# A change to a kernel

A Trainium2 kernel in raw Bass. Each change is traced through the code before it is run; then its result is given, and at the end why.

## The inputs

From the reference program:

~~~python
D_MODEL = 1024
BATCH = 1
SEQ = 512
DEPTH = 1
GLA_HEADS = 4
GLA_DK = 64
GLA_DV = 128
GLA_LOWRANK = 16
GLA_GATE_NORM = 16.0
GLA_CHUNK = 64
SWA_HEADS = 8
SWA_KV_HEADS = 2
SWA_HD = 64
WINDOW = 128
ROPE_THETA = 500000.0
ROPE_DIMS = SWA_HD // 4
N_GROUPS = 4
EXPERTS_PER_GROUP = 8
TOP_K_IN_GROUP = 2
D_EXPERT = 256
EPS = 1e-6
GLA_WIDTH = GLA_HEADS * GLA_DV
SWA_WIDTH = SWA_HEADS * SWA_HD
MIX_WIDTH = GLA_WIDTH + SWA_WIDTH
IN_SIZES = (GLA_HEADS * GLA_DK,
            GLA_HEADS * GLA_DK,
            GLA_WIDTH,
            GLA_WIDTH,
            GLA_LOWRANK,
            SWA_WIDTH,
            SWA_KV_HEADS * SWA_HD,
            SWA_KV_HEADS * SWA_HD)
IN_WIDTH = sum(IN_SIZES)
kernel_name = "hymba_gla_swa_sink_hier_moe_adaln"
_drawn_inputs = setup_inputs
def setup_inputs(seed: int = 0) -> dict:
    key = jax.random.key(seed)
    ks = jax.random.split(key, 24)
    D, L = D_MODEL, DEPTH
    nrm = lambda k, shape, s: jax.random.normal(k, shape, jnp.float32) * s
    return {
        "x": nrm(ks[0], (BATCH, SEQ, D), 1.0),
        "c": nrm(ks[1], (BATCH, D), 1.0),
        "positions": (jnp.arange(SEQ, dtype=jnp.int32)[None, :]
                      + jax.random.randint(ks[2], (BATCH, 1), 0, 1024, dtype=jnp.int32)),
        "ada_w": nrm(ks[3], (L, D, 6 * D), D ** -0.5),
        "ada_b": nrm(ks[4], (L, 6 * D), 0.02),
        "norm_mix_g": 1.0 + nrm(ks[5], (L, D), 0.02),
        "w_in": nrm(ks[6], (L, D, IN_WIDTH), D ** -0.5),
        "gla_w_a2": nrm(ks[7], (L, GLA_LOWRANK, GLA_HEADS * GLA_DK), GLA_LOWRANK ** -0.5),
        "gla_b_a2": nrm(ks[8], (L, GLA_HEADS * GLA_DK), 0.02),
        "gla_norm_g": 1.0 + nrm(ks[9], (L, GLA_HEADS, GLA_DV), 0.02),
        "swa_sinks": nrm(ks[10], (L, SWA_HEADS), 0.5),
        "w_out": nrm(ks[11], (L, MIX_WIDTH, D), MIX_WIDTH ** -0.5),
        "norm_ffn_g": 1.0 + nrm(ks[12], (L, D), 0.02),
        "w_grp": nrm(ks[13], (L, D, N_GROUPS), D ** -0.5),
        "b_grp": nrm(ks[14], (L, N_GROUPS), 0.01),
        "w_exp": nrm(ks[15], (L, D, N_GROUPS * EXPERTS_PER_GROUP), D ** -0.5),
        "b_exp": nrm(ks[16], (L, N_GROUPS * EXPERTS_PER_GROUP), 0.01),
        "w_gate": nrm(ks[17], (L, N_GROUPS, EXPERTS_PER_GROUP, D, D_EXPERT), D ** -0.5),
        "w_up": nrm(ks[18], (L, N_GROUPS, EXPERTS_PER_GROUP, D, D_EXPERT), D ** -0.5),
        "w_down": nrm(ks[19], (L, N_GROUPS, EXPERTS_PER_GROUP, D_EXPERT, D), D_EXPERT ** -0.5),
        "final_norm_g": 1.0 + nrm(ks[20], (D,), 0.02),
    }
def setup_inputs(seed=0):
    import zlib
    import numpy as np
    out = dict(_drawn_inputs(seed))
    spreads = {}
    factors = {'gla_b_a2': 5.789,
     'gla_norm_g': 7.24,
     'swa_sinks': 17.935,
     'b_grp': 20.055,
     'b_exp': 20.404,
     'final_norm_g': 9.08,
     'norm_ffn_g': 4.301}
    for name, (base, spread) in spreads.items():
        noise = np.random.default_rng([zlib.crc32(name.encode()), seed]).standard_normal(out[name].shape)
        drawn = base * np.exp(spread * noise) if base else spread * noise
        out[name] = __import__('jax').numpy.asarray(drawn.astype(out[name].dtype))
    for name, factor in factors.items():
        out[name] = (out[name] * factor).astype(out[name].dtype)
    return out
~~~

## The kernel

This version passes the check below. Parts that the changes do not touch are left out, as marked.

~~~python
from contextlib import ExitStack
import numpy as np
import concourse.bass as bass
from concourse import mybir
P = 128
SEQ, D = 512, 1024
NB = SEQ // P
KD = D // P
GH, DK, DV, RANK = 4, 64, 128, 16
CHUNK = 64
SH, SKV, HD = 8, 2, 64
ROPE = HD // 4
# ... lines 13 to 15 left out
NE = NG * EPG
F = 256
FC = F // P
# ... lines 19 to 24 left out
WIN = CSV + SKV * HD
CHUNKS = [(CA, CA + 512), (CA + 512, WIN), (CQ, CV), (CV, CG), (CG, CA)]
NCH = len(CHUNKS)
PARTS = [1, 0, 2, 4, 3, 5]
PC = 512
NPC = 2 * len(PARTS)
KH = KD // 2
TILE = 64
DEEP = SEQ // TILE - 1
ROWS = SEQ
# ... lines 35 to 42 stand in the diff
AX = mybir.AxisListType.X
def _projected(n, first, second, mods=()):
    last = n + 1 == NB
    return ([first, ("gla_decay", n), ("probs_turn", n), second, *mods, ("gla_operands", n)] +
            ([] if last else [("attn_turn", n + 1)]) + [("attn_value", n), ("gla_scores", n)] +
            ([("gate_scale", 0), ("mix_turn", 0)] if last else [("attn_score", n + 1)]) + [("gla_output", n)] +
# ... lines 49 to 70 left out
def layer_kernel(nc, x, c, positions, ada_w, ada_b, norm_mix_g, w_in, gla_w_a2, gla_b_a2, gla_norm_g,
                 swa_sinks, w_out, norm_ffn_g, w_grp, b_grp, w_exp, b_exp, w_gate, w_up, w_down,
                 final_norm_g, out):
    h_rows = nc.dram_tensor("h_rows", [2 * SEQ, D], F32, kind="Internal").ap()
    y_rows = nc.dram_tensor("y_rows", [2 * SEQ, D], F32, kind="Internal").ap()
    table = nc.dram_tensor("pair_table", [ROWS * NE, 1], I32, kind="Internal").ap()
    with ExitStack() as ctx:
        def sb(name, shape, dt=F32):
            return ctx.enter_context(nc.sbuf_tensor(name, shape, dt))
        def sem(name):
            return ctx.enter_context(nc.semaphore(name))
        CW = [hi - lo for lo, hi in CHUNKS]
        ring = sb("ring", [P, KD * WIN])
# ... lines 84 to 90 left out
        wide = sb("wide", [P, KD * D])
# ... lines 92 to 98 left out
        hreg = sb("hreg", [P, KD * SEQ])
# ... lines 100 to 116 left out
        krm = shared(2, 1536, 512).rearrange("p (h c d) -> p h c d", h=GH, c=2)
        gkT = shared(2, 2048, 256).rearrange("p (h t) -> p h t", h=2)
        aT = shared(2, 2304, 512).rearrange("p (h t) -> p h t", h=GH)
# ... lines 120 to 128 stand in the diff
        skT = sb("skT", [P, SKV, NB, P])
        lowT = sb("lowT", [32, SEQ])
        wa2 = sb("wa2", [RANK + 1, GH * DK])
        fin_g = amp_f
        gt_fh = gt_f[:, 0:D // 2]
# ... lines 134 to 154 left out
        ps = [ctx.enter_context(nc.psum_tensor(f"ps{i}", [P, 512], F32)) for i in range(8)]
# ... lines 156 to 197 left out
        squares2, mean2, rstd2, h_ready = (
            sem(n) for n in ('squares2', 'mean2', 'rstd2', 'h_ready'))
        h_st0, h_st1, h_st2, h_st3 = (
            sem(n) for n in ('h_st0', 'h_st1', 'h_st2', 'h_st3'))
        h_turned, h_col = (
            sem(n) for n in ('h_turned', 'h_col'))
        logits_ready, logits_read, pairs_marked, places_ready = (
            sem(n) for n in ('logits_ready', 'logits_read', 'pairs_marked', 'places_ready'))
        slot_ready, router_step, router_exps, table_set = (
# ... lines 207 to 218 stand in the diff
            sem(n) for n in ('scat0', 'scat1', 'scat2', 'scat3'))
        e_turned, e_tokens_dve, e_tokens_act, e_gate_up = (
            sem(n) for n in ('e_turned', 'e_tokens_dve', 'e_tokens_act', 'e_gate_up'))
        e_silu, e_act, e_act_turned, e_act_copied = (
# ... lines 223 to 231 stand in the diff
            sem(n) for n in ('y_in3', 'y1_added', 'y2_added', 'y_squared'))
        y_mean, y_rstd, ynorm, out_done = (
# ... lines 234 to 237 left out
        x_v = x.rearrange("a (b p) d -> (a b) p d", p=P)
        out_v = out.rearrange("a (b p) d -> (a b) p d", p=P)
# ... lines 240 to 252 stand in the diff
        scat = [scat0, scat1, scat2, scat3]
        hb = hreg[:, 0:2 * D].rearrange("p (a d) -> p a d", a=2)
        hcT = hreg[:, 2 * D:3 * D].rearrange("p (k t) -> p k t", k=KD)
        rt = hreg[:, 3 * D:4 * D]
        mixT = [ring[:, at_c[0] + i * D:at_c[0] + (i + 1) * D].rearrange("p (k t) -> p k t", k=KD) for i in range(2)]
        sq2t = ring[:, at_c[0] + 2 * D:at_c[0] + 3 * D]
# ... lines 259 to 268 left out
        pair_i = sb("pair_i", [P, 2 * NB], I32)
        halves = sb("halves", [P, 1])
        nths = rt[:, 924:924 + XT]
        depths = rt[:, 940:940 + DEEP]
        extra_i = rt[:, 948:949].bitcast(I32)
        xtile_i = rt[:, 950:950 + 2 * XT].bitcast(I32).rearrange("p (a n) -> p a n", a=2)
# ... lines 275 to 282 stand in the diff
        def take(n):
            EOFF[0] += n
# ... lines 285 to 291 stand in the diff
        xmask = take(XT * NE).rearrange("p (t n) -> p t n", t=XT)
        xdeep = take(DEEP * NE).rearrange("p (n m) -> p n m", n=NE)
        assert EOFF[0] <= NB * WIN
        padt = shared(1, 2048, ROWS * NE // P // 2).bitcast(I32)
        mo_t = shared(0, 3 * D, D)
        y_sb = [[ring[:, (2 * b + r) * D:(2 * b + r + 1) * D] for r in range(2)] for b in range(NB)]
# ... lines 298 to 311 left out
        def _(sp):
# ... lines 313 to 345 left out
            win(4)
            piece(11)
# ... lines 348 to 411 stand in the diff
                        .then_inc(y_in[r][b], 16)
            for b in range(NB):
# ... lines 414 to 419 left out
        def _(pool):
# ... lines 421 to 469 left out
            pool.dma_start(table.rearrange("(p a n) o -> p a (n o)", p=P, a=2),
                           padt.unsqueeze(1).broadcast_to([P, 2, ROWS * NE // P // 2])).then_inc(table_out, 16)
            for st in MIXER_ORDER:
# ... lines 473 to 476 left out
                elif st[0] == "places":
# ... lines 478 to 481 left out
                    for i in (b, NB + b):
                        pool.indirect_dma_start(
                            out=table, out_offset=bass.IndirectOffsetOnAxis(ap=slot_i[:, i:i + 1], axis=0),
                            in_=pair_i[:, i:i + 1], in_offset=None).then_inc(ids_out, 16)
                elif st == ("out_proj", 3, 0):
                    pool.wait_ge(mix_copied, 2 * NB)
                    for i in range(2):
                        pool.memset(hg[i], 0.0).then_inc(hg_init, 1)
                    pool.iota(depths, pattern=[[TILE, DEEP]], base=TILE, channel_multiplier=0, **imp)\
# ... lines 491 to 502 stand in the diff
            last_half = pool.to_reg(4 * SEQ - 1)
            def hold():
                pool.sem_inc(dma_let, 1)
            def gather(from_ids, into, done):
                pool.indirect_dma_start(out=into, out_offset=None, in_=h_rows,
                                        in_offset=bass.IndirectOffsetOnAxis(ap=from_ids, axis=0),
                                        bounds_check=last_row, oob_is_err=False).then_inc(done, 16)
            def scatter(at, src, done):
# ... lines 511 to 563 stand in the diff
        @block.scalar
        def _(act):
# ... lines 566 to 599 left out
            for st in MIXER_ORDER:
                kind = st[0]
                if kind in ("proj", "mod"):
# ... lines 603 to 610 left out
                    else:
                        i = st[1]
                        part, cols = PARTS[i // 2], slice((i % 2) * PC, (i % 2 + 1) * PC)
# ... lines 614 to 616 left out
                        if part == 5:
                            rows = slice((i % 2) * TILE, (i % 2 + 1) * TILE)
                            act.activation(gt_fh[rows, :], ps[bank_of(st)][rows, :], ACT.Copy).then_inc(turn_free, 1)
                        else:
                            act.activation(dst[:, cols], ps[bank_of(st)][:, :], ACT.Copy).then_inc(turn_free, 1)
                elif kind == "low_turn":
                    act.wait_ge(low_turned, 1)
                    act.activation(lowT[0:RANK, :], ps[7][0:RANK, :], ACT.Copy).then_inc(low_ready, 1)
# ... lines 625 to 635 left out
                elif kind == "attn_turn":
# ... lines 637 to 640 left out
                    for kv in range(SKV):
                        for half in range(2):
                            act.activation(skT[half * HD:(half + 1) * HD, kv, n, :], ps[4][kv * HD:(kv + 1) * HD, 0:P],
                                           ACT.Copy).then_inc(attn_copied, 1)
# ... lines 645 to 652 left out
                elif kind == "probs_turn":
                    n = st[1]
                    for i in range(1, 4, 2):
                        act.wait_ge(probs_turned, 4 * n + i + 1)
                        if n == 0:
                            act.activation(probsT[:, 2 * i:2 * i + 2, 1, :],
                                           ps[3 + i][:, :].rearrange("p (h c q) -> p h c q", h=2, c=2)[:, :, 1, :],
                                           ACT.Copy).then_inc(probs_copied, 1)
                        else:
                            act.activation(probsT[:, 2 * i:2 * i + 2, :, :],
                                           ps[3 + i][:, :].rearrange("p (h c q) -> p h c q", h=2, c=2),
                                           ACT.Copy).then_inc(probs_copied, 1)
# ... lines 665 to 687 left out
                elif kind == "gate":
                    b = st[1]
                    act.wait_ge(turn_free, TURN[("proj", 4, b)] + 1)
                    act.activation(proj[:, b, CG:CA], proj[:, b, CG:CA], ACT.Silu).then_inc(gate_ready, 1)
# ... lines 692 to 696 left out
                elif kind == "out_proj":
                    b, i = st[1:]
                    cols = slice(512 * i, 512 * (i + 1))
                    act.wait_ge(x1_done, 2 * b + i + 1)
                    act.activation(sq2t[:, cols], xres[:, b, cols], ACT.Square, scale=D ** -0.5,
# ... lines 702 to 707 stand in the diff
                                       ACT.Copy).then_inc(h_col, 1)
                elif kind == "gla_output":
# ... lines 710 to 713 left out
                    act.activation(osq, ps[2][:, :], ACT.Square).then_inc(gla_squared, 1)
            act.wait_ge(router_step, 1)
# ... lines 716 to 721 stand in the diff
                    .then_inc(e_tokens_act, 1)
            def silu(e, u):
                act.wait_ge(e_gate_up, e + 1)
                act.activation(sg[u % 2], ps[2 + u % 2][0:TILE, 0:F], ACT.Silu).then_inc(e_silu, 1)
            def hidden(e, u):
# ... lines 727 to 756 stand in the diff
                for i in range(2):
                    cols = slice(512 * i, 512 * (i + 1))
                    act.wait_ge(y2_added, 2 * b + i + 1)
                    act.activation(y_sb[b][0][:, cols], xres[:, b, cols], ACT.Square, scale=D ** -0.5,
                                   accum_out=ssq[:, 8 + 4 * i + b:9 + 4 * i + b]).then_inc(y_squared, 1)
        @block.vector
        def _(dve):
            links = [0]
            def link(ins):
                links[0] += 1
                ins.then_inc(chain, 1)
                dve.wait_ge(chain, links[0])
# ... lines 769 to 773 left out
            def piece(i):
# ... lines 775 to 780 left out
                for k in range(KD):
# ... lines 782 to 790 left out
                    else:
                        dve.wait_ge(ada_rows, KD * n + k - 1)
                        dve.scalar_tensor_tensor(out=to, in0=w, scalar=csil[:, k:k + 1], in1=to,
                                                 op0=ALU.mult, op1=ALU.add).then_inc(ada_rows, 1)
                dve.wait_ge(brow_in, 16 * (n + 1))
                dve.wait_ge(ada_rows, KD * n + KD - 1)
                dve.tensor_tensor(a[0:1, :], a[0:1, :], brow, ALU.add).then_inc(bias_added, 1)
                dve.wait_ge(ada_rows, KD * (n + 1))
                dve.wait_ge(bias_added, n + 1)
                dve.tensor_tensor(a, a, acc2, ALU.add).then_inc(acc_ready, 1)
            piece(0)
            dve.wait_ge(ssq_ready, NB)
            dve.tensor_scalar(ssq[:, 0:NB], ssq[:, 0:NB], 1.0 / D, EPS, ALU.mult, ALU.add).then_inc(mean1_ready, 1)
            for half in range(2):
# ... lines 805 to 814 left out
                dve.scalar_tensor_tensor(out=mcol[:, 3, cols], in0=mcol[:, 0, cols], scalar=1.0, in1=mcol[:, 2, cols],
                                         op0=ALU.add, op1=ALU.mult).then_inc(col_vec, 1)
                dve.wait_ge(col_vec, half + 1)
                for k in (4 * half, 4 * half + 2):
                    dve.wait_ge(x_turned, k + 1)
                    dve.tensor_scalar(hT[:, k, :], ps[X_BANK[k]][:, :], mcol[:, 3, k:k + 1], mcol[:, 1, k:k + 1],
                                      ALU.mult, ALU.add).then_inc(h_dve, 1)
# ... lines 822 to 836 left out
            dve.tensor_scalar(ang[:, 1, :], ang[:, 1, :], float(np.pi / 2), None, ALU.add).then_inc(ang_ready, 1)
# ... lines 838 to 850 left out
            for st in MIXER_ORDER:
# ... lines 852 to 854 left out
                elif kind == "amp":
                    dve.wait_ge(small_in, SMALL)
                    dve.wait_ge(turn_free, TURN[("mod", 7)] + 1)
                    dve.scalar_tensor_tensor(out=amp_f[:, :], in0=gt_f[:, :], scalar=1.0,
                                             in1=amp_f[:, :], op0=ALU.add, op1=ALU.mult).then_inc(amp_ready, 1)
# ... lines 860 to 946 left out
                elif kind == "gla_scores":
# ... lines 948 to 955 left out
                    for h in range(GH):
                        dve.scalar_tensor_tensor(out=state[CHUNK:P, h, :], in0=state[0:CHUNK, h, :],
                                                 scalar=dec[0:CHUNK, 2 * h:2 * h + 1], in1=kv[0:CHUNK, h, :],
                                                 op0=ALU.mult, op1=ALU.add).then_inc(gla_state, 1)
# ... lines 960 to 971 left out
                elif kind == "out_proj":
# ... lines 973 to 978 left out
                    dve.tensor_tensor(xres[:, b, cols], xres[:, b, cols], t, ALU.add).then_inc(x1_done, 1)
                elif kind == "norm2":
                    b = st[1]
                    dve.wait_ge(squares2, 2 * b + 2)
                    dve.scalar_tensor_tensor(out=ssq[:, 8 + b:9 + b], in0=ssq[:, 8 + b:9 + b], scalar=EPS,
# ... lines 984 to 990 stand in the diff
                        link(dve.scalar_tensor_tensor(out=hb[:, b % 2, cols], in0=xres[:, b, cols],
                                                      scalar=rstd[:, 8 + b:9 + b], in1=amp_f[:, cols],
                                                      op0=ALU.mult, op1=ALU.mult))
                        dve.tensor_tensor(hb[:, b % 2, cols], hb[:, b % 2, cols], sh_f[:, cols], ALU.add)\
                            .then_inc(h_ready, 1)
                elif kind == "router":
                    b = st[1]
                    dve.wait_ge(logits_ready, b + 1)
                    dve.tensor_tensor(lg[:, b, :], ps[0][:, 0:NR], br[:, :], ALU.add).then_inc(logits_read, 1)
# ... lines 1000 to 1011 left out
                    dve.tensor_tensor(cnt[:, b, :], oh1[:, b, :], oh2[:, b, :], ALU.add).then_inc(pairs_marked, 1)
                elif kind == "places":
# ... lines 1014 to 1019 left out
                    place = rt[:, 40:48].rearrange("p (r b) -> p b r", r=2)[:, b, :]
# ... lines 1021 to 1023 left out
                elif kind == "gla_output":
# ... lines 1025 to 1027 left out
                    for h in range(GH):
                        dve.scalar_tensor_tensor(out=state[0:CHUNK, h, :], in0=state[CHUNK:P, h, :],
                                                 scalar=dec[CHUNK:P, 2 * h + 1:2 * h + 2], in1=kv[CHUNK:P, h, :],
                                                 op0=ALU.mult, op1=ALU.add).then_inc(gla_state, 1)
# ... lines 1032 to 1045 left out
            dve.wait_ge(hg_init, 4)
            link(dve.tensor_tensor(xdeep, ps[2][:, 0:NE].unsqueeze(2).broadcast_to([P, NE, DEEP]),
                                   depths.unsqueeze(1).broadcast_to([P, NE, DEEP]), ALU.is_gt))
            dve.tensor_reduce(more, xdeep, AX, ALU.add).then_inc(router_step, 1)
            dve.wait_ge(router_step, 3)
            link(dve.tensor_tensor_scan(runs, ones[:, 0:NE], more, 0.0, ALU.mult, ALU.add))
            link(dve.tensor_copy(extra_i, runs[:, NE - 1:NE]))
# ... lines 1053 to 1058 stand in the diff
            link(dve.tensor_scalar(xcol[:, 3, :], xcol[:, 2, :], float(TILE * NE), float(TILE * NE),
                                   ALU.mult, ALU.add))
            link(dve.tensor_copy(xtile_i[:, 0, :], xcol[:, 0, :]))
            dve.tensor_copy(xtile_i[:, 1, :], xcol[:, 3, :]).then_inc(extra_ready, 1)
# ... lines 1063 to 1068 left out
            def turn(n, i):
                dve.wait_ge(e_turned, n + 1)
                dve.tensor_copy(heT[i][:, 0:4, :], ps[0][:, :].rearrange("p (k t) -> p k t", k=4))\
                    .then_inc(e_tokens_dve, 1)
# ... lines 1073 to 1111 stand in the diff
                for i in range(2):
                    cols = slice(512 * i, 512 * (i + 1))
                    dve.scalar_tensor_tensor(out=y1[:, cols], in0=y1[:, cols], scalar=topw[:, 0, b:b + 1],
                                             in1=xres[:, b, cols], op0=ALU.mult, op1=ALU.add).then_inc(y1_added, 1)
                for i in range(2):
# ... lines 1117 to 1120 left out
                    dve.scalar_tensor_tensor(out=xres[:, b, cols], in0=y2[:, cols], scalar=topw[:, 1, b:b + 1],
                                             in1=y1[:, cols], op0=ALU.mult, op1=ALU.add).then_inc(y2_added, 1)
            def finish(b):
                dve.wait_ge(y_squared, 2 * b + 2)
                dve.scalar_tensor_tensor(out=ssq[:, 8 + b:9 + b], in0=ssq[:, 8 + b:9 + b], scalar=EPS,
                                         in1=ssq[:, 12 + b:13 + b], op0=ALU.add, op1=ALU.add).then_inc(y_mean, 1)
# ... lines 1127 to 1139 left out
        def _(pe):
# ... lines 1141 to 1180 left out
            for st in MIXER_ORDER:
# ... lines 1182 to 1326 left out
                elif kind == "h_turn":
# ... lines 1328 to 1331 left out
                    for i in range(2):
                        pe.wait_ge(h_ready, 2 * b + i + 1)
# ... lines 1334 to 1336 left out
                        mm.then_inc(h_turned, 1)
# ... lines 1338 to 1352 left out
                elif kind == "places":
# ... lines 1354 to 1359 left out
                    here = ps[place_bank(b)][:, 0:NE]
                    for a in range(b):
                        pe.matmul(here, ones[:, :], cnt[:, a, :], start=a == 0, stop=False)
                    pe.matmul(here, ustrict[:, :], cnt[:, b, :], start=b == 0, stop=True).then_inc(places_ready, 1)
# ... lines 1364 to 1369 left out
            def turn_tile(src, done):
                for i in range(2):
                    for k in range(4 * i, 4 * i + 4):
                        rows = src.rearrange("t (p k) -> t k p", k=KD)[:, k, :]
                        mm = pe.transpose(ps[i][:, (k % 4) * P:(k % 4 + 1) * P], rows, ident[:, :])
                mm.then_inc(done, 1)
            def gate_up(bank, w, hx, done):
                for k in range(KD):
                    pe.matmul(ps[bank][0:TILE, 0:F], hx[:, k, :], wg_sb[w][:, k, :], start=k == 0, stop=k == KD - 1)
                    mm = pe.matmul(ps[bank][TILE:P, 0:F], hx[:, k, :], wu_sb[w][:, k, :], start=k == 0,
                                   stop=k == KD - 1)
                mm.then_inc(done, 1)
            def turn_hidden(bank, a, done):
                for f in range(FC):
                    mm = pe.transpose(ps[bank][:, f * TILE:(f + 1) * TILE], a[:, f * P:(f + 1) * P],
                                      ident[0:TILE, 0:TILE])
                mm.then_inc(done, 1)
            def down_tile(bank, w, a, done):
                for f in range(FC):
                    for i in range(2):
# ... lines 1390 to 1452 stand in the diff
def kernel(**inputs):
    import concourse.bacc as bacc
# ... lines 1455 to 1465 left out
~~~

## The check

Each version is built for the chip and then run in the instruction-level simulator with its race detector on. The run must end, and the outputs must be finite and agree with the reference within bounds. A version can fail by a data race, a semaphore race, a deadlock, NaN or inf, wrong values, a read of memory that it has not written, or a refusal by the build. The simulator fills memory that was never written with NaN and refuses most reads of bytes that still belong to an earlier tile.

## Change 1, to the kernel above

~~~diff
--- before.py
+++ after.py
@@ -35,8 +35,10 @@
 XT = 2 * SEQ // TILE - 1
 PAD = 8192
 BIG = 1.0e30
-SLOTS = 4
-NP = NE // 2
+SLOTS = 5
+OUTS = 4
+NT = NE + 1
+NP = (NT + 1) // 2
 F32, I32, U32 = mybir.dt.float32, mybir.dt.int32, mybir.dt.uint32
 ALU = mybir.AluOpType
 ACT = mybir.ActivationFunctionType
@@ -120,9 +122,9 @@
         state = shared(2, 2816, 512).rearrange("p (h v) -> p h v", h=GH)
         kdec = shared(2, 3328, 256)
         osq = shared(2, 3584, 512)
-        gt_a = sb("gt_a", [P, D])
+        early = sb("early", [P, 2 * D])
+        gt_a, sh_f = early[:, 0:D], early[:, D:2 * D]
         amp_f = sb("amp_f", [P, D])
-        sh_f = sb("sh_f", [P, D])
         gt_f = sb("gt_f", [P, D])
         gla_g = sb("gla_g", [P, GH * DV])
         sqT = sb("sqT", [P, 4, P])
@@ -207,12 +209,12 @@
             sem(n) for n in ('slot_ready', 'router_step', 'router_exps', 'table_set'))
         table_out, ids_out, tab_in, extra_ready = (
             sem(n) for n in ('table_out', 'ids_out', 'tab_in', 'extra_ready'))
-        w_in0, w_in1, w_in2, w_in3 = (
-            sem(n) for n in ('w_in0', 'w_in1', 'w_in2', 'w_in3'))
-        wd_in0, wd_in1, wd_in2, wd_in3 = (
-            sem(n) for n in ('wd_in0', 'wd_in1', 'wd_in2', 'wd_in3'))
-        hg_init, ids_ready, idx_ready, pair_ready = (
-            sem(n) for n in ('hg_init', 'ids_ready', 'idx_ready', 'pair_ready'))
+        w_in0, w_in1, w_in2, w_in3, w_in4 = (
+            sem(n) for n in ('w_in0', 'w_in1', 'w_in2', 'w_in3', 'w_in4'))
+        wd_in0, wd_in1, wd_in2, wd_in3, wd_in4 = (
+            sem(n) for n in ('wd_in0', 'wd_in1', 'wd_in2', 'wd_in3', 'wd_in4'))
+        hg_init, ids_ready, xids_in, xidx_ready = (
+            sem(n) for n in ('hg_init', 'ids_ready', 'xids_in', 'xidx_ready'))
         dma_let, gath0, gath1 = (
             sem(n) for n in ('dma_let', 'gath0', 'gath1'))
         scat0, scat1, scat2, scat3 = (
@@ -223,9 +225,8 @@
             sem(n) for n in ('e_silu', 'e_act', 'e_act_turned', 'e_act_copied'))
         e_down, e_out = (
             sem(n) for n in ('e_down', 'e_out'))
-        ov_ids, ov_idx, ov_free, ov_done = (
-            sem(n) for n in ('ov_ids', 'ov_idx', 'ov_free', 'ov_done'))
-        pe_let = sem('pe_let')
+        ov_free, ov_done, pe_let = (
+            sem(n) for n in ('ov_free', 'ov_done', 'pe_let'))
         fg_in, y_in0, y_in1, y_in2 = (
             sem(n) for n in ('fg_in', 'y_in0', 'y_in1', 'y_in2'))
         y_in3, y1_added, y2_added, y_squared = (
@@ -240,13 +241,15 @@
         gate_v = w_gate.rearrange("l g e (p k) f -> (l g e) p (k f)", k=KD)
         up_v = w_up.rearrange("l g e (p k) f -> (l g e) p (k f)", k=KD)
         down_v = w_down.rearrange("l g e (k p) d -> (l g e) p k d", p=P)
-        SLOT = 2 * KD * F + FC * D
-        slot = [ring[:, i * SLOT:(i + 1) * SLOT] for i in range(3)] + [wide[:, 0:SLOT]]
-        wg_sb = [t[:, 0:KD * F].rearrange("p (k f) -> p k f", k=KD) for t in slot]
-        wu_sb = [t[:, KD * F:2 * KD * F].rearrange("p (k f) -> p k f", k=KD) for t in slot]
-        wd_sb = [t[:, 2 * KD * F:SLOT].rearrange("p (k d) -> p k d", k=FC) for t in slot]
-        w_sem = [w_in0, w_in1, w_in2, w_in3]
-        wd_sem = [wd_in0, wd_in1, wd_in2, wd_in3]
+        PART = KD * F
+        part = [[ring[:, (3 * i + a) * PART:(3 * i + a + 1) * PART] for a in range(3)] for i in range(3)]
+        part += [[wide[:, a * PART:(a + 1) * PART] for a in range(3)]]
+        part += [[hreg[:, 0:PART], early[:, :], wide[:, 3 * PART:4 * PART]]]
+        wg_sb = [t[0].rearrange("p (k f) -> p k f", k=KD) for t in part]
+        wu_sb = [t[1].rearrange("p (k f) -> p k f", k=KD) for t in part]
+        wd_sb = [t[2].rearrange("p (k d) -> p k d", k=FC) for t in part]
+        w_sem = [w_in0, w_in1, w_in2, w_in3, w_in4]
+        wd_sem = [wd_in0, wd_in1, wd_in2, wd_in3, wd_in4]
         h_stored = [h_st0, h_st1, h_st2, h_st3]
         gath = [gath0, gath1]
         y_halves = y_rows.rearrange("r (a d) -> (r a) d", a=2)
@@ -275,8 +278,7 @@
         ids = rt[:, 640:640 + NE].bitcast(I32)
         scat_ids = rt[:, 672:672 + NE].bitcast(I32)
         gath_ids = rt[:, 704:704 + NP].bitcast(I32)
-        now = rt[:, 720:726].bitcast(I32)
-        xids = rt[:, 726:728].bitcast(I32)
+        xids = rt[:, 724:726].bitcast(I32)
         xrun = rt[:, 736:736 + 4 * NE].rearrange("p (a n) -> p a n", a=4)
         xcol = rt[:, 864:864 + 4 * XT].rearrange("p (a n) -> p a n", a=4)
         EOFF = [0]
@@ -285,7 +287,7 @@
             return pflat[:, EOFF[0] - n:EOFF[0]]
         hg = [take(D) for i in range(2)]
         heT = [take(KD * P).rearrange("p (k t) -> p k t", k=KD) for i in range(2)]
-        eo = [take(D // 2) for i in range(SLOTS)]
+        eo = [take(D // 2) for i in range(OUTS)]
         sg = [take(F)[TILE:P, :] for i in range(2)]
         eact = [take(F)[0:TILE, :] for i in range(2)]
         eactT = [take(FC * TILE).rearrange("p (c t) -> p c t", c=FC) for i in range(2)]
@@ -348,64 +350,58 @@
             sp.wait_ge(turn_ready, TURN[("mod", NPC - 1)] + 1)
             sp.dma_start(wout_sb, w_out_v).then_inc(wout_in, 16)
             def gates(e, u):
-                sp.dma_start(slot[u][:, 0:KD * F], gate_v[e]).then_inc(w_sem[u], 16)
-                sp.dma_start(slot[u][:, KD * F:2 * KD * F], up_v[e]).then_inc(w_sem[u], 16)
-            def expert(e, u):
-                gates(e, u)
+                sp.dma_start(part[u][0], gate_v[e]).then_inc(w_sem[u], 16)
+                sp.dma_start(part[u][1], up_v[e]).then_inc(w_sem[u], 16)
+            def downs(e, u):
                 sp.dma_start(wd_sb[u], down_v[e]).then_inc(wd_sem[u], 16)
-            def store_h(b):
-                sp.wait_ge(h_ready, 2 * (b + 1))
-                for r in range(2):
-                    sp.dma_start(h_rows[r * SEQ + b * P:r * SEQ + (b + 1) * P, :], hb[:, b % 2, :])\
-                        .then_inc(h_stored[b], 16)
+            def places_of(e, at, n):
+                with nc.allow_non_contiguous_dma("one id a place"):
+                    for a in range(2):
+                        sp.dma_start(xids[a * TILE:(a + 1) * TILE, 0:1],
+                                     table[bass.ds(at, TILE * NE), :]
+                                     .rearrange("(q e) o -> q (e o)", e=NE)[:, bass.ds(e, 1)]).then_inc(xids_in, 16)
             sp.wait_ge(turn_ready, len(TURN))
-            expert(0, 0)
-            store_h(0)
+            gates(0, 0)
+            downs(0, 0)
             sp.wait_ge(gate_scaled, NB)
-            expert(1, 1)
-            for b in range(1, NB):
-                store_h(b)
+            gates(1, 1)
+            downs(1, 1)
             sp.wait_ge(out_proj_done, 2 * NB)
             sp.wait_ge(squares2, 2 * NB)
             sp.wait_ge(x1_done, 2 * NB)
-            expert(2, 2)
-            sp.wait_ge(ids_out, 16 * 2 * NB)
-            for a in range(2):
-                sp.dma_start(ids[a * TILE:(a + 1) * TILE, :],
-                             table[0:TILE * NE, :].rearrange("(q e) o -> q (e o)", e=NE)).then_inc(tab_in, 16)
-            sp.wait_ge(gath[1], 16)
-            expert(3, 3)
-            def refill(j):
-                for u in range(SLOTS):
-                    e = SLOTS * j + u
-                    sp.wait_ge(e_gate_up, SLOTS * (j - 1) + u + 1)
-                    gates(e, u)
-                    sp.wait_ge(e_down, SLOTS * (j - 1) + u + 1)
-                    sp.dma_start(wd_sb[u], down_v[e]).then_inc(wd_sem[u], 16)
-            with sp.Fori(1, NE // SLOTS) as j:
-                refill(j)
+            for e in range(2, 4):
+                gates(e, e)
+                downs(e, e)
+            sp.wait_ge(h_ready, 2 * NB)
+            sp.wait_ge(h_turned, 2 * NB)
+            for b in range(NB):
+                sp.wait_ge(h_stored[b], 16)
+            gates(4, 4)
+            downs(4, 4)
             sp.wait_ge(extra_ready, 1)
+            first = sp.value_load(xtile_i[0:1, 0, 0:1], min_val=0, max_val=NE - 1)
+            first_at = sp.value_load(xtile_i[0:1, 1, 0:1], min_val=0, max_val=DEEP * TILE * NE)
+            places_of(first, first_at, 0)
+            for n in range(SLOTS, NT):
+                sp.wait_ge(e_gate_up, n - SLOTS + 1)
+                gates(n if n < NE else first, n % SLOTS)
+                sp.wait_ge(e_down, n - SLOTS + 1)
+                downs(n if n < NE else first, n % SLOTS)
             extra = sp.value_load(extra_i[0:1, 0:1], min_val=0, max_val=XT)
-            with sp.If(extra > 0):
-                sp.wait_ge(e_down, NE - SLOTS + 1)
+            with sp.If(extra > 1):
+                sp.wait_ge(e_down, NT)
                 sp.sem_inc(ov_free, 1)
-                with sp.Fori(0, extra) as m:
+                with sp.Fori(1, extra) as m:
                     e = sp.value_load(xtile_i[0:1, 0, bass.ds(m, 1)], min_val=0, max_val=NE - 1)
                     at = sp.value_load(xtile_i[0:1, 1, bass.ds(m, 1)], min_val=0, max_val=DEEP * TILE * NE)
-                    sp.wait_ge(ov_free, m + 1)
-                    sp.dma_start(slot[0][:, 0:KD * F], gate_v[e]).then_inc(w_sem[0], 16)
-                    sp.dma_start(slot[0][:, KD * F:2 * KD * F], up_v[e]).then_inc(w_sem[0], 16)
-                    sp.dma_start(wd_sb[0], down_v[e]).then_inc(wd_sem[0], 16)
-                    with nc.allow_non_contiguous_dma("one id a place"):
-                        for a in range(2):
-                            sp.dma_start(xids[a * TILE:(a + 1) * TILE, 0:1],
-                                         table[bass.ds(at, TILE * NE), :]
-                                         .rearrange("(q e) o -> q (e o)", e=NE)[:, bass.ds(e, 1)])\
-                                .then_inc(ov_ids, 16)
-                sp.wait_ge(ov_free, extra + 1)
+                    sp.wait_ge(ov_free, m + 0)
+                    gates(e, NT % SLOTS)
+                    downs(e, NT % SLOTS)
+                    places_of(e, at, m)
+                sp.wait_ge(ov_free, extra + 0)
                 sp.sem_inc(ov_done, 1)
-            for i in range(4):
-                sp.wait_ge(scat[i], 16 * (NE // 4))
+            for i in range(OUTS):
+                sp.wait_ge(scat[i], 16 * len(range(i, NT, OUTS)))
             for b in range(NB):
                 for r in range(2):
                     sp.dma_start(y_sb[b][r], y_rows[r * SEQ + b * P:r * SEQ + (b + 1) * P, :])\
@@ -491,12 +487,12 @@
                         .then_inc(hg_init, 1)
                     pool.iota(nths, pattern=[[1, XT]], base=0, channel_multiplier=0, **imp).then_inc(hg_init, 1)
             for b in range(NB):
-                pool.wait_ge(h_stored[b], 2 * 16)
+                pool.wait_ge(h_stored[b], 16)
             pool.wait_ge(hg_init, 4)
             pool.wait_ge(tab_in, 2 * 16)
             pairs = ids.rearrange("p (n a) -> p a n", a=2)
             for a in range(2):
-                pool.tensor_copy(gath_ids[a * TILE:(a + 1) * TILE, :], pairs[a * TILE:(a + 1) * TILE, a, :])\
+                pool.tensor_copy(gath_ids[a * TILE:(a + 1) * TILE, 0:NE // 2], pairs[a * TILE:(a + 1) * TILE, a, :])\
                     .then_inc(ids_ready, 1)
             pool.wait_ge(ids_ready, 2)
             last_row = pool.to_reg(2 * SEQ - 1)
@@ -511,53 +507,45 @@
                 pool.indirect_dma_start(out=y_halves, out_offset=bass.IndirectOffsetOnAxis(ap=at, axis=0),
                                         in_=src, in_offset=None, bounds_check=last_half, oob_is_err=False)\
                     .then_inc(done, 16)
-            for i in range(2):
-                gather(gath_ids[:, i:i + 1], hg[i], gath[i])
+            def gather_pair(n):
+                if n >= 2:
+                    pool.wait_ge(e_turned, n - 1)
+                if n < NE // 2:
+                    gather(gath_ids[:, n:n + 1], hg[n % 2], gath[n % 2])
+                else:
+                    pool.wait_ge(xids_in, 2 * 16)
+                    pool.tensor_scalar(xids[:, 1:2], xids[:, 0:1], 2.0, halves[:, 0:1], ALU.mult, ALU.add)\
+                        .then_inc(xidx_ready, 1)
+                    gather(xids[0:TILE, 0:1], hg[n % 2][0:TILE, :], gath[n % 2])
+            for n in range(2):
+                gather_pair(n)
             pool.tensor_scalar(scat_ids, ids, 2.0, halves[:, 0:1], ALU.mult, ALU.add).then_inc(ids_ready, 1)
+            gather_pair(2)
             pool.wait_ge(ids_ready, 3)
-            def pair_ahead(n, i):
-                there = n if isinstance(n, int) else pool.snap(n + 0)
-                pool.wait_ge(e_turned, n - 1)
-                pool.tensor_copy(now[:, 4 + i:5 + i], gath_ids[:, bass.ds(there, 1)]).then_inc(idx_ready, 1)
-                pool.wait_ge(idx_ready, n - 1)
-                hold()
-                gather(now[:, 4 + i:5 + i], hg[i], gath[i])
-            def give(e, u, j, first):
-                here = e if isinstance(e, int) else pool.snap(e + 0)
-                if not first:
-                    pool.wait_ge(scat[u], 16 * j)
-                    hold()
-                pool.tensor_copy(now[:, u:u + 1], scat_ids[:, bass.ds(here, 1)]).then_inc(pair_ready, 1)
-                pool.wait_ge(pair_ready, e + 1)
-                pool.wait_ge(e_out, e + 1)
-                hold()
-                scatter(now[:, u:u + 1], eo[u], scat[u])
-            def group(j, first=False, last=False):
-                for u in range(SLOTS):
-                    if u % 2 == 0 and not last:
-                        pair_ahead(2 * j + 2 + u // 2, u // 2)
-                    give(SLOTS * j + u, u, j, first)
-            group(0, first=True)
-            with pool.Fori(1, NE // SLOTS - 1) as j:
-                group(j)
-            group(NE // SLOTS - 1, last=True)
+            for n in range(NT):
+                if n % 2 == 0 and n // 2 + 3 < NP:
+                    gather_pair(n // 2 + 3)
+                if n == NE:
+                    pool.wait_ge(xidx_ready, 1)
+                pool.wait_ge(e_out, n + 1)
+                scatter(scat_ids[:, n:n + 1] if n < NE else xids[:, 1:2], eo[n % OUTS], scat[n % OUTS])
             pool.wait_ge(extra_ready, 1)
             extra = pool.value_load(extra_i[0:1, 0:1], min_val=0, max_val=XT)
-            with pool.If(extra > 0):
-                for i in range(4):
-                    pool.wait_ge(scat[i], 16 * (NE // 4))
-                with pool.Fori(0, extra) as m:
-                    pool.wait_ge(ov_ids, (m + 1) * 32)
+            with pool.If(extra > 1):
+                for i in range(OUTS):
+                    pool.wait_ge(scat[i], 16 * len(range(i, NT, OUTS)))
+                with pool.Fori(1, extra) as m:
+                    pool.wait_ge(xids_in, (m + 1) * 32)
                     hold()
                     pool.tensor_scalar(xids[:, 1:2], xids[:, 0:1], 2.0, halves[:, 0:1], ALU.mult, ALU.add)\
-                        .then_inc(ov_idx, 1)
-                    pool.wait_ge(ov_idx, m + 1)
+                        .then_inc(xidx_ready, 1)
+                    pool.wait_ge(xidx_ready, m + 1)
                     hold()
-                    gather(xids[0:TILE, 0:1], hg[0][0:TILE, :], gath[0])
-                    pool.wait_ge(e_out, m + NE + 1)
+                    gather(xids[0:TILE, 0:1], hg[NP % 2][0:TILE, :], gath[NP % 2])
+                    pool.wait_ge(e_out, m + NT)
                     hold()
-                    scatter(xids[:, 1:2], eo[0], scat[0])
-                    pool.wait_ge(scat[0], (m + NE // SLOTS + 1) * 16)
+                    scatter(xids[:, 1:2], eo[NT % OUTS], scat[NT % OUTS])
+                    pool.wait_ge(scat[NT % OUTS], (m + len(range(NT % OUTS, NT, OUTS))) * 16)
                     pool.sem_inc(ov_free, 1)
             for b in range(NB):
                 power(8 + b, 1, y_mean, b + 1, y_rstd)
@@ -702,6 +690,9 @@
                                    accum_out=ssq[:, 8 + 4 * i + b:9 + 4 * i + b]).then_inc(squares2, 1)
                 elif kind == "h_turn":
                     b = st[1]
+                    act.wait_ge(h_ready, 2 * (b + 1))
+                    act.dma_start(h_rows.rearrange("(r t) d -> t r d", r=2)[b * P:(b + 1) * P, :, :],
+                                  hb[:, b % 2, :].unsqueeze(1).broadcast_to([P, 2, D])).then_inc(h_stored[b], 16)
                     for i in range(2):
                         act.wait_ge(h_turned, 2 * b + i + 1)
                         act.activation(hcT[:, 4 * i:4 * i + 4, :], ps[i][:, :].rearrange("p (k t) -> p k t", k=4),
@@ -716,6 +707,10 @@
             act.activation(rt[:, 0:16], rt[:, 0:16], ACT.Exp).then_inc(router_exps, 1)
             act.wait_ge(router_step, 2)
             act.activation(rt[:, 32:36], rt[:, 32:36], ACT.Exp).then_inc(router_exps, 1)
+            act.wait_ge(ids_out, 16 * 2 * NB)
+            for a in range(2):
+                act.dma_start(ids[a * TILE:(a + 1) * TILE, :],
+                              table[0:TILE * NE, :].rearrange("(q e) o -> q (e o)", e=NE)).then_inc(tab_in, 16)
             def turn(n, i):
                 act.wait_ge(e_turned, n + 1)
                 act.activation(heT[i][:, 4:8, :], ps[1][:, :].rearrange("p (k t) -> p k t", k=4), ACT.Copy)\
@@ -727,30 +722,19 @@
                 act.wait_ge(e_act_turned, e + 1)
                 act.activation(eactT[u % 2], ps[6 + u % 2][:, 0:FC * TILE].rearrange("p (c t) -> p c t", c=FC),
                                ACT.Copy).then_inc(e_act_copied, 1)
-            def group(j, last=False):
-                for u in range(SLOTS):
-                    e = SLOTS * j + u
-                    silu(e, u)
-                    if u % 2 and not (last and u == SLOTS - 1):
-                        turn(2 * j + (u + 1) // 2, (u + 1) // 2 % 2)
-                    hidden(e, u)
             turn(0, 0)
-            group(0)
-            with act.Fori(1, NE // SLOTS - 1) as j:
-                group(j)
-            group(NE // SLOTS - 1, last=True)
+            for n in range(NT):
+                silu(n, n)
+                if n % 2 and (n + 1) // 2 < NP:
+                    turn((n + 1) // 2, (n + 1) // 2 % 2)
+                hidden(n, n)
             act.wait_ge(extra_ready, 1)
             extra = act.value_load(extra_i[0:1, 0:1], min_val=0, max_val=XT)
-            with act.If(extra > 0):
-                with act.Fori(0, extra) as m:
-                    act.wait_ge(e_turned, m + NP + 1)
-                    act.activation(heT[0][:, 4:8, 0:TILE], ps[1][:, :].rearrange("p (k t) -> p k t", k=4)[:, :, 0:TILE],
-                                   ACT.Copy).then_inc(e_tokens_act, 1)
-                    act.wait_ge(e_gate_up, m + NE + 1)
-                    act.activation(sg[0], ps[2][0:TILE, 0:F], ACT.Silu).then_inc(e_silu, 1)
-                    act.wait_ge(e_act_turned, m + NE + 1)
-                    act.activation(eactT[0], ps[6][:, 0:FC * TILE].rearrange("p (c t) -> p c t", c=FC), ACT.Copy)\
-                        .then_inc(e_act_copied, 1)
+            with act.If(extra > 1):
+                with act.Fori(1, extra) as m:
+                    turn(m + NP - 1, NP % 2)
+                    silu(m + NT - 1, NT)
+                    hidden(m + NT - 1, NT)
             act.wait_ge(h_ready, 2 * NB)
             act.dma_start(fin_g[:, :], final_norm_g.unsqueeze(0).broadcast_to([P, D])).then_inc(fg_in, 16)
             for b in range(NB):
@@ -984,7 +968,7 @@
                                              in1=ssq[:, 12 + b:13 + b], op0=ALU.add, op1=ALU.add).then_inc(mean2, 1)
                     dve.wait_ge(rstd2, b + 1)
                     if b >= 2:
-                        dve.wait_ge(h_stored[b - 2], 2 * 16)
+                        dve.wait_ge(h_stored[b - 2], 16)
                         dve.wait_ge(h_turned, 2 * (b - 1))
                     for i in range(2):
                         cols = slice(512 * i, 512 * (i + 1))
@@ -1053,6 +1037,7 @@
             link(dve.tensor_tensor(xmask, runs.unsqueeze(1).broadcast_to([P, XT, NE]),
                                    nths.unsqueeze(2).broadcast_to([P, XT, NE]), ALU.is_le))
             link(dve.tensor_reduce(xcol[:, 0, :], xmask, AX, ALU.add))
+            link(dve.tensor_scalar(xcol[:, 0, :], xcol[:, 0, :], float(NE - 1), None, ALU.min))
             link(dve.tensor_tensor(xmask, xmask, more.unsqueeze(1).broadcast_to([P, XT, NE]), ALU.mult))
             link(dve.tensor_reduce(xcol[:, 1, :], xmask, AX, ALU.add))
             link(dve.tensor_tensor(xcol[:, 2, :], nths, xcol[:, 1, :], ALU.subtract))
@@ -1073,39 +1058,26 @@
             def product(e, u):
                 dve.wait_ge(e_silu, e + 1)
                 dve.tensor_tensor(eact[u % 2], sg[u % 2], ps[2 + u % 2][TILE:P, 0:F], ALU.mult).then_inc(e_act, 1)
-            def give(e, u, j, first):
-                dve.wait_ge(e_down, e + 1)
-                if not first:
-                    dve.wait_ge(scat[u], 16 * j)
-                dve.tensor_tensor(eo[u], ps[4 + u % 2][:, :], gt_fh, ALU.mult).then_inc(e_out, 1)
-            def group(j, first=False, last=False):
-                for u in range(SLOTS):
-                    e = SLOTS * j + u
-                    product(e, u)
-                    if u % 2 and not (last and u == SLOTS - 1):
-                        turn(2 * j + (u + 1) // 2, (u + 1) // 2 % 2)
-                    if u:
-                        give(e - 1, u - 1, j, first)
-                    elif not first:
-                        give(e - 1, SLOTS - 1, j - 1, isinstance(j, int) and j == 1)
+            def give(n, i, used):
+                dve.wait_ge(e_down, n + 1)
+                if used:
+                    dve.wait_ge(scat[i], 16 * used)
+                dve.tensor_tensor(eo[i], ps[4 + n % 2][:, :], gt_fh, ALU.mult).then_inc(e_out, 1)
             turn(0, 0)
-            group(0, first=True)
-            group(1)
-            with dve.Fori(2, NE // SLOTS - 1) as j:
-                group(j)
-            group(NE // SLOTS - 1, last=True)
-            give(NE - 1, SLOTS - 1, NE // SLOTS - 1, False)
+            for n in range(NT):
+                product(n, n)
+                if n % 2 and (n + 1) // 2 < NP:
+                    turn((n + 1) // 2, (n + 1) // 2 % 2)
+                if n:
+                    give(n - 1, (n - 1) % OUTS, (n - 1) // OUTS)
+            give(NE, NE % OUTS, NE // OUTS)
             extra = dve.value_load(extra_i[0:1, 0:1], min_val=0, max_val=XT)
-            with dve.If(extra > 0):
-                with dve.Fori(0, extra) as m:
-                    dve.wait_ge(e_turned, m + NP + 1)
-                    dve.tensor_copy(heT[0][:, 0:4, 0:TILE],
-                                    ps[0][:, :].rearrange("p (k t) -> p k t", k=4)[:, :, 0:TILE])\
-                        .then_inc(e_tokens_dve, 1)
-                    dve.wait_ge(e_silu, m + NE + 1)
-                    dve.tensor_tensor(eact[0], sg[0], ps[2][TILE:P, 0:F], ALU.mult).then_inc(e_act, 1)
-                    dve.wait_ge(e_down, m + NE + 1)
-                    dve.tensor_tensor(eo[0], ps[4][:, :], gt_fh, ALU.mult).then_inc(e_out, 1)
+            with dve.If(extra > 1):
+                with dve.Fori(1, extra) as m:
+                    turn(m + NP - 1, NP % 2)
+                    product(m + NT - 1, NT)
+                    dve.wait_ge(e_down, m + NT)
+                    dve.tensor_tensor(eo[NT % OUTS], ps[4 + NT % 2][:, :], gt_fh, ALU.mult).then_inc(e_out, 1)
             def add_experts(b):
                 y1, y2 = y_sb[b]
                 dve.wait_ge(y_in[0][b], 16)
@@ -1390,63 +1362,50 @@
                         mm = pe.matmul(ps[bank][i * TILE:(i + 1) * TILE, :], a[:, f, :],
                                        wd_sb[w][:, f, 512 * i:512 * (i + 1)], start=f == 0, stop=f == FC - 1)
                 mm.then_inc(done, 1)
-            def turn(n, i, j):
-                pe.wait_ge(gath[i], 16 * (j + 1))
+            def turn(n, i, landed):
+                pe.wait_ge(gath[i], 16 * landed)
                 turn_tile(hg[i], e_turned)
-            def down(e, u, j, first):
-                pe.wait_ge(e_act_copied, e + 1)
-                pe.wait_ge(wd_sem[u], 16 * (j + 1))
-                if not (first and u < 2):
-                    pe.wait_ge(e_out, e - 1)
-                down_tile(4 + u % 2, u, eactT[u % 2], e_down)
-            def hidden(e, u):
-                pe.wait_ge(e_act, e + 1)
-                pe.sem_inc(pe_let, 1)
-                turn_hidden(6 + u % 2, eact[u % 2], e_act_turned)
-            def group(j, first=False, last=False):
-                for u in range(SLOTS):
-                    e = SLOTS * j + u
-                    if u % 2 == 0:
-                        pe.wait_ge(e_tokens_act, 2 * j + u // 2 + 1)
-                        pe.wait_ge(e_tokens_dve, 2 * j + u // 2 + 1)
-                    pe.wait_ge(w_sem[u], 32 * (j + 1))
-                    if not (first and u < 2):
-                        pe.wait_ge(e_act, e - 1)
-                    gate_up(2 + u % 2, u, heT[u // 2][:, :, (u % 2) * TILE:(u % 2 + 1) * TILE], e_gate_up)
-                    if u == 1:
-                        turn(2 * j + 1, 1, j)
-                    elif u == 3 and not last:
-                        turn(2 * j + 2, 0, j + 1)
-                    if u:
-                        down(e - 1, u - 1, j, first)
-                    elif not first:
-                        down(e - 1, SLOTS - 1, j - 1, False)
-                    hidden(e, u)
+            def down(n):
+                pe.wait_ge(e_act_copied, n + 1)
+                pe.wait_ge(wd_sem[n % SLOTS], 16 * (n // SLOTS + 1))
+                if n >= 2:
+                    pe.wait_ge(e_out, n - 1)
+                down_tile(4 + n % 2, n % SLOTS, eactT[n % 2], e_down)
             pe.wait_ge(slot_ready, NB)
             pe.wait_ge(router_step, 3)
-            turn(0, 0, 0)
-            group(0, first=True)
-            with pe.Fori(1, NE // SLOTS - 1) as j:
-                group(j)
-            group(NE // SLOTS - 1, last=True)
-            down(NE - 1, SLOTS - 1, NE // SLOTS - 1, False)
+            turn(0, 0, 1)
+            for n in range(NT):
+                if n % 2 == 0:
+                    pe.wait_ge(e_tokens_act, n // 2 + 1)
+                    pe.wait_ge(e_tokens_dve, n // 2 + 1)
+                pe.wait_ge(w_sem[n % SLOTS], 32 * (n // SLOTS + 1))
+                if n >= 2:
+                    pe.wait_ge(e_act, n - 1)
+                gate_up(2 + n % 2, n % SLOTS, heT[n // 2 % 2][:, :, (n % 2) * TILE:(n % 2 + 1) * TILE], e_gate_up)
+                if n % 2 and (n + 1) // 2 < NP:
+                    turn((n + 1) // 2, (n + 1) // 2 % 2, (n + 1) // 4 + 1)
+                if n:
+                    down(n - 1)
+                pe.wait_ge(e_act, n + 1)
+                turn_hidden(6 + n % 2, eact[n % 2], e_act_turned)
+            down(NE)
             pe.wait_ge(extra_ready, 1)
             extra = pe.value_load(extra_i[0:1, 0:1], min_val=0, max_val=XT)
-            with pe.If(extra > 0):
-                pe.wait_ge(e_out, NE)
-                with pe.Fori(0, extra) as m:
-                    pe.wait_ge(gath[0], (m + NP // 2 + 1) * 16)
-                    turn_tile(hg[0], e_turned)
-                    pe.wait_ge(e_tokens_act, m + NP + 1)
-                    pe.wait_ge(e_tokens_dve, m + NP + 1)
-                    pe.wait_ge(w_sem[0], (m + NE // SLOTS + 1) * 32)
-                    gate_up(2, 0, heT[0][:, :, 0:TILE], e_gate_up)
-                    pe.wait_ge(e_act, m + NE + 1)
+            with pe.If(extra > 1):
+                pe.wait_ge(e_out, NT)
+                s, i = NT % SLOTS, NT % 2
+                with pe.Fori(1, extra) as m:
+                    turn(NP, NP % 2, m + len(range(NP % 2, NP, 2)))
+                    pe.wait_ge(e_tokens_act, m + NP)
+                    pe.wait_ge(e_tokens_dve, m + NP)
+                    pe.wait_ge(w_sem[s], (m + len(range(s, NT, SLOTS))) * 32)
+                    gate_up(2 + i, s, heT[NP % 2][:, :, 0:TILE], e_gate_up)
+                    pe.wait_ge(e_act, m + NT)
                     pe.sem_inc(pe_let, 1)
-                    turn_hidden(6, eact[0], e_act_turned)
-                    pe.wait_ge(e_act_copied, m + NE + 1)
-                    pe.wait_ge(wd_sem[0], (m + NE // SLOTS + 1) * 16)
-                    down_tile(4, 0, eactT[0], e_down)
+                    turn_hidden(6 + i, eact[i], e_act_turned)
+                    pe.wait_ge(e_act_copied, m + NT)
+                    pe.wait_ge(wd_sem[s], (m + len(range(s, NT, SLOTS))) * 16)
+                    down_tile(4 + i, s, eactT[i], e_down)
 _INS = ["x", "c", "positions", "ada_w", "ada_b", "norm_mix_g", "w_in", "gla_w_a2", "gla_b_a2", "gla_norm_g",
         "swa_sinks", "w_out", "norm_ffn_g", "w_grp", "b_grp", "w_exp", "b_exp", "w_gate", "w_up", "w_down",
         "final_norm_g"]
~~~

### Trace

1. The hunks, in order.
   - Constants: SLOTS 5, OUTS 4, NT 33, NP 17.
   - `early` replaces the `gt_a` and `sh_f` allocations.
   - Semaphores: `w_in4`, `wd_in4`, `xids_in`, `xidx_ready` come in; `idx_ready`, `pair_ready`, `ov_ids`, `ov_idx` go.
   - `part` gives slot 4 three pieces: hreg, `early`, and the tail of `wide`.
   - rt: `now` goes and `xids` moves to columns 724:726. `eo` keeps four buffers.
   - SP: unrolled weight stream, earlier slot 3 load, new `places_of(first)`. The waits on `ids_out` and `gath[1]` are removed.
   - Pool: unrolled gathers and scatters, with tile 32 always run.
   - ACT: issues the h_rows stores and the `ids` loads; expert loop unrolled.
   - DVE: `h_stored` threshold becomes 16, a `min` is added on xcol, and the loop is unrolled.
   - PE: unrolled loop, with the tail for `extra > 1`.

2. Space and names. `early` has 2D columns, the same as the two old tensors. Four semaphores go and four come. `gath_ids` now ends at 704+17 = 721, below `xids` at 724, which ends at 726, below `xrun` at 736. Nothing collides.

3. Slot geometry. PART = 8*256 = 2048. Ring slots 0..2 keep their old 6144-column positions. Slot 3 is `wide` 0:6144 and slot 4's down part is `wide` 6144:8192, the exact end of `wide`. Its gate part, `hreg[:, 0:2048]`, is exactly `hb`, clear of `hcT` (2048:3072) and `rt` (3072:4096).

4. Is slot 4 loaded over live data? `hb` is read by the ACT store and by the PE turns. SP waits on `h_turned` 8 and on 16 from every `h_stored[b]`. `sh_f` is last read by the add that raises `h_ready`, and SP waits for 8. The out_proj work comes under `out_proj_done` and `x1_done`, both 8. The definition of `wout_sb` is left out, so other users of `wide` cannot be traced; the printed users close.

5. The h_rows store. The destination view is [128,2,1024] and the source is `hb` broadcast over two copies. A DMA source may repeat. The one DMA gives 16, matching the new threshold in DVE and Pool. ACT waits `h_ready` 2(b+1) first, so the data is ready. DVE's norm2(2) waits `h_stored[0]` before overwriting `hb[:, 0]`. The list order is left out, but `h_turned` already asks for h_turn 0 there. Nothing printed shows a cycle.

6. Weight counts on PE. Tile 0 waits `w_sem[0]` 32, tile 4 waits `w_sem[4]` 32, tile 5 waits `w_sem[0]` 64. Tile 32 uses slot 2 and waits 32*7 = 224; tiles 2,7,...,32 are seven loads. SP issues gates 5 after `e_gate_up` 1 and downs 5 after `e_down` 1. Gates 32 need `e_gate_up` 28, which covers tile 27, slot 2's previous user. Each load follows full consumption of its predecessor, so two fills of one slot never mix their increments.

7. Gather counts. `gather_pair(n)` waits `e_turned` n-1, so `hg[n%2]` is free. PE turn 1 (tile 1) waits 16, turn 2 (tile 3) 32, turn 16 (tile 31) (32//4+1)*16 = 144. Buffer 0 receives gathers 0,2,...,16, which is nine. Closed.

8. Is there a Pool cycle? At n=0 Pool waits `e_turned` 2, raised in PE tile 1 before `down(0)`. At n=26 it issues gather 16 after `e_turned` 15, which is turn 14, at PE tile 27. Reaching that needs `down(25)`, hence `e_out` 24, whose DVE give of tile 23 needs scatter 19; Pool has issued scatters 0..25. Gather 16 also needs `xids_in` 32. SP posts that after `extra_ready`, which DVE raises before its expert loop. No cycle.

9. Expert buffers. Tile n overwrites bank 2+n%2 after `e_act` n-1 and bank 4+n%2 after `e_out` n-1. `down(n-1)` waits `e_act_copied` n before the turn into bank 6+n%2. `give(32, 0, 8)` waits `scat[0]` 128; the final waits are 144 for scat 0 and 128 for the others. All agree.

10. Tile 32 when extra is 0. The column sum would be 32; the new `min` makes it 31. xcol 2 is 0 and xcol 3 is 2048, within the value_load bound. The places read are then padding: 8192 exceeds `last_row`, and its scatter index exceeds `last_half`, so both are skipped. Stale `hg` rows are earlier, written data. Finite and correct.

11. Who writes what `places_of(first)` reads? It reads `table[bass.ds(at, TILE * NE), :]` in DRAM. The bytes come from Pool's `indirect_dma_start(out=table, ...)`, counted as `.then_inc(ids_out, 16)`, eight in all. The old SP had `sp.wait_ge(ids_out, 16 * 2 * NB)` ahead of every table read. The change moves that wait to ACT as `act.wait_ge(ids_out, 16 * 2 * NB)`, beside the `ids` loads.

12. Does anything else order SP after those scatters? SP's printed waits before `places_of(first, first_at, 0)` are `turn_ready`, `gate_scaled`, `out_proj_done`, `squares2`, `x1_done`, `h_ready`, `h_turned`, `h_stored` and `extra_ready`. The `h_stored` DMAs are issued by ACT before its `ids_out` wait. `extra_ready` comes from DVE arithmetic on counts in `ps[2]`, after `hg_init` 4 and `router_step` 3. The printed `hg_init` increments sit on Pool memsets and iotas, not on scatter completion, and ACT's `router_exps` increments precede its `ids_out` wait. `e_gate_up`, which would carry the order through Pool's gathers, is waited on only after `places_of`. Some DVE lines around the run computation are left out; no printed line supplies an edge.

13. Would queue order help? The reader is issued from SP and the writers from Pool. The Trainium skill's DMA page says nothing orders DMAs across the 16 engines and that a dependent DMA must be issued after the first one's full completion count. With extra at least 1, a late id can be missed. Even where the timing is kind, the read and the writes to `pair_table` stay unordered.

14. The `extra > 1` tail. m=1 waits `xids_in` 64, `gath[1]` (1+8)*16 = 144 and `w_sem[3]` (1+6)*32 = 224; slot 3 has had tiles 3,...,28, six loads. These fit. A smaller doubt: the first `xids` tensor_scalar is waited for only by Pool's `xidx_ready` 1, while SP rewrites `xids` after `e_down` 33. That edge rests on Pool's issue order, and this tail is data dependent.

15. Weighing. Counts, banks and slots close. The leading fault is the removed `ids_out` wait: with `extra` at least 1, SP's id read of `table` races Pool's id scatters. The `xids` rewrite ranks behind it. The forecast is a reported data race, tempered by the omitted DVE lines, which could hold an edge.

Verdict before the run: it fails with a data race (chance of passing: 39 in 100).

### Result

The version failed with a data race.

~~~text
RaceCondition: Single-core race (core 0)
READ(pair_table) without proper synchronization with prior op WRITE(pair_table) that updates ids_out to 112, but this READ only waited on ids_out >= 0. Both are SDMA packets (numbered per (queue, engine) ring, over the whole run, in the order their producers registered them): prior is packet #7 on SWDGE queue 0 (qPoolDynamic) engine 10; current is packets on HWDGE queue of SP (qSPDynamicHW) engines 0,1,2,3,4,5,6,7,8,9,10,11,12,13,14,15 (#62 on engine 0): different DMA queues, and nothing but a waited semaphore orders packets across queues. Remedy: wait the earlier DMA's semaphore before issuin [cut]
Prior Instruction I-553 :  PL DMACopy out=[dt.int32@pair_table_set:[[1, 16384], [1, 1]]] in=[dt.int32@pair_i_set+3:[[8, 128], [1, 1]], dt.int32@slot_i_set+3:[[8, 128], [1, 1]], R[Pool_last_index_551]] queue=qPoolDynamic mode=Copy oob_is_err=True cce_op=AluOpType.bypass single_packet=False ant_dge_precooked=False  update:S[ids_out]+=16
Current Instruction I-181 :  SP DMACopy out=[dt.int32@hreg_set+3796:[[4096, 64], [1, 1]], R64[SP_bcreg0_lo:SP_bcreg0_hi]] in=[dt.int32@pair_table_set:R[SP_tmp_179][[32, 64], [1, 1]], R64[SP_bcreg0_lo:SP_bcreg0_hi]] queue=qSPDynamicHW mode=Copy oob_is_err=True cce_op=AluOpType.bypass single_packet=False ant_dge_precooked=False  update:S[xids_in]+=16
~~~

## Trying a fix

Steps 11 and 12 found it: SP DMACopy I-181 reads pair_table while counting ids_out >= 0; Pool scatter I-553 raises it to 112. All eight scatters need 128. SP's later xids rewrite, doubted in step 14, likewise lacks a wait on Pool's read; both get one.

~~~diff
--- before.py
+++ after.py
@@ -382,4 +382,5 @@
             first = sp.value_load(xtile_i[0:1, 0, 0:1], min_val=0, max_val=NE - 1)
             first_at = sp.value_load(xtile_i[0:1, 1, 0:1], min_val=0, max_val=DEEP * TILE * NE)
+            sp.wait_ge(ids_out, 16 * 2 * NB)
             places_of(first, first_at, 0)
             for n in range(SLOTS, NT):
@@ -391,4 +392,5 @@
             with sp.If(extra > 1):
                 sp.wait_ge(e_down, NT)
+                sp.wait_ge(xidx_ready, 1)
                 sp.sem_inc(ov_free, 1)
                 with sp.Fori(1, extra) as m:
~~~

SP now issues the id reads after all eight scatters land, since 16 * 2 * NB is 128. Pool posts these before its expert gathers, so no cycle forms. The tail's xidx_ready 1 comes before scatter 32, and its second increment needs SP's later xids_in, so that count is safe too. Left-out users of wide, ring and hreg, and the data-dependent tail, may still hide a fault. Chance of passing: 83 in 100.

The patched version passed the check.

The pass confirms that the wait on `ids_out` orders SP's id reads after Pool's eight scatters, and that it fits without a cycle; the patched version was not run on a chip. This cures the race. The `xidx_ready` wait was not tested alone, so the need for it is not proven.

## Why change 1 failed

The deciding rule comes from the message and the Trainium skill's DMA page: different queues are unordered, and a waited completion semaphore at its full count orders a dependent DMA. Before the change, SP's wait ahead of its `ids` loads also covered its later overflow reads.

A chip is exposed too: with `extra` at least 1, a late id could be read as what the table held before. With `extra` 0 no scatter writes the places read, so the values would survive provided that the padding had landed by then; the lines that would order SP's read after the padding write are left out.

The trace in hindsight. The forecast was right. Step 11 found the moved wait and step 12 decided the case by listing SP's remaining waits. Step 12 rested partly on left-out DVE lines, and the message's `ids_out >= 0` settles that doubt. Step 4 left other users of `wide` unseen, and the patched version passes with that layout. Step 14's doubt about `xids` got its own wait, but whether the check's inputs enter the `extra > 1` tail is not printed, so it stays open whether that wait was needed.

To carry over. When a DMA load and the semaphore wait before it move to another issuing engine, list every later read of the same DRAM tensor left on the old engine and find the wait that still orders each after its writers.
